# A change to a kernel

A Trainium2 kernel in Tile. Each change is traced through the code before it is run; then its result is given, and at the end why.

## The inputs

From the reference program:

~~~python
D_MODEL = 1024
BATCH = 1
SEQ = 512
DEPTH = 2
GRID_W = 64
CTX_LEN = 256
CHUNK = 64
GLA_HEADS = 4
GLA_DK = 64
GLA_DV = 128
GLA_GATE_RANK = 16
GLA_GATE_TAU = 16.0
ATT_Q_HEADS = 8
ATT_KV_HEADS = 2
ATT_HEAD_DIM = 64
ATT_GROUP = ATT_Q_HEADS // ATT_KV_HEADS
ROPE_AXIS_DIM = ATT_HEAD_DIM // 2
ROPE_THETA = 10000.0
Q_BLOCK = 128
HGRN_HEADS = 8
HGRN_DF = 128
HGRN_DV = D_MODEL // HGRN_HEADS
D_FF = ((8 * D_MODEL + 3 * 256 - 1) // (3 * 256)) * 256
EVEN_SIZES = (GLA_HEADS * GLA_DK, GLA_HEADS * GLA_DK, GLA_HEADS * GLA_DV, GLA_HEADS * GLA_DV, 2 * GLA_GATE_RANK,
              ATT_Q_HEADS * ATT_HEAD_DIM, ATT_KV_HEADS * ATT_HEAD_DIM, ATT_KV_HEADS * ATT_HEAD_DIM)
ODD_SIZES = (HGRN_HEADS * HGRN_DF,) * 3 + (HGRN_HEADS * HGRN_DV,) * 2
EVEN_MIX = GLA_HEADS * GLA_DV + ATT_Q_HEADS * ATT_HEAD_DIM
ODD_MIX = HGRN_HEADS * HGRN_DV
DEPTH_2 = 1
N_BRANCHES = 2
EPS = 1e-6
F32 = jnp.float32
DN_HEADS = 8
DN_DK = 128
DN_DV = 128
DN_CONV = 5
DN_CHUNK = 64
def setup_inputs(seed=0):
    out = dict(first_inputs(seed))
    for name, value in second_inputs(seed + 1).items():
        if name != "x":
            out[name + "_2"] = value
    return out
def setup_inputs(seed=0):
    import zlib
    import numpy as np
    out = dict(_drawn_inputs(seed))
    spreads = {}
    factors = {'norm_post_mix': 2.925,
     'norm_pre_ffn': 2.74,
     'norm_post_ffn': 3.254,
     'gla_b_gate': 5.496,
     'gla_out_norm': 4.129,
     'att_q_norm': 8.0,
     'att_k_norm': 8.0,
     'hgrn_lower_bounds': 8.0,
     'hgrn_out_norm': 4.314,
     'ctx_2': 3.491,
     'ada_b_2': 3.054,
     'norm1_g_2': 7.563,
     'norm2_g_2': 4.283,
     'dn_norm_g_2': 8.0,
     'q_a_norm_g_2': 8.0,
     'kv_a_norm_g_2': 8.0,
     'q_norm_g_2': 8.0,
     'k_norm_g_2': 8.0}
    for name, (base, spread) in spreads.items():
        noise = np.random.default_rng([zlib.crc32(name.encode()), seed]).standard_normal(out[name].shape)
        drawn = base * np.exp(spread * noise) if base else spread * noise
        out[name] = jnp.asarray(drawn.astype(out[name].dtype))
    for name, factor in factors.items():
        out[name] = (out[name] * factor).astype(out[name].dtype)
    return out
~~~

## The kernel

This version passes the check below. Parts that the changes do not touch are left out, as marked.

~~~python
import math
from itertools import chain
from contextlib import ExitStack, contextmanager
import numpy as np
import concourse.bass as bass
import concourse.tile as tile
from concourse import mybir
FT = mybir.dt.float32
FR = mybir.dt.float32r
I32 = mybir.dt.int32
U32 = mybir.dt.uint32
U8 = mybir.dt.uint8
# ... lines 13 to 17 left out
KT = 8
CTX = 256
LAT = 512
TOK = CTX + LAT
FF = 2816
NF = FF // 128
# ... lines 24 to 34 left out
def blocks_of(t0, t1):
    n = t1 - t0
    if n <= 512:
        return [(t0, t1)]
    h = n // 2
    return [(t0, t0 + h), (t0 + h, t1)]
# ... lines 41 to 51 left out
class Scratch:
# ... lines 53 to 61 left out
    def ring(self, name, n, *shape):
        if name not in self.rings:
            self.rings[name] = [[self.take(*shape) for _ in range(n)], 0]
# ... lines 65 to 81 left out
        self.chunks, self.of = [], []
# ... lines 83 to 103 left out
class Builder:
    def __init__(self, tc, aps, es):
# ... lines 106 to 117 left out
        self.pp, self.banks = None, {}
        self.st, self.tp = "st", Temps(self)
        self.psum(mm=4, st=2, mod=2)
# ... lines 121 to 159 left out
    def on(self, st="st", temps=None):
        was = self.st, self.tp
        self.st, self.tp = st, temps or self.tp
        yield
        self.st, self.tp = was
    def psum(self, **tags):
        self.pes.close()
        self.pp = self.pes.enter_context(self.tc.tile_pool(name="pp", bufs=1, space=PS))
        self.banks = tags
    def bank(self, tag="mm"):
        w = 1024 if tag.endswith("2") else 512
        return self.pp.tile([128, w], FT, name=tag, tag=tag, bufs=self.banks[tag])
# ... lines 172 to 175 left out
    def sbank(self):
        return self.bank(self.st)
# ... lines 178 to 184 left out
    def lo_engine(self, psum=False):
        self.rr += 1
        return self.nc.gpsimd if (self.rr % 3 == 0 and not psum) else self.nc.vector
# ... lines 188 to 198 left out
    def split(self, hi, lo, src, psum=False):
        self.nc.scalar.copy(hi, src)
        self.lo_engine(psum).tensor_sub(lo, src, fview(hi))
    def ws(self, w, unit, kt, x, blocks, evac):
        self.ws_jobs(w, unit, kt, [(x, t0, t1, evac) for t0, t1 in blocks])
    def ws_jobs(self, w, unit, kt, jobs):
        parts = w.get(unit)
        for x, t0, t1, evac in jobs:
            evac(self.products(parts, kt, x, t0, t1), t0, t1)
    def products(self, w, kt, x, t0, t1):
        nc = self.nc
        (wh, wl), (xh, xl) = w, x
        ps = self.bank()[:, :t1 - t0]
# ... lines 212 to 217 left out
    def by_block(self, w, units, kt, x, blocks, evac, then=None, first=None):
# ... lines 219 to 221 left out
        for t0, t1 in blocks:
            for i, p in enumerate(parts):
                evac(i, self.products(p, kt, x, t0, t1), t0, t1)
            if then:
                then(t0, t1)
    def ast(self, w, units, kt, n, x, toks, evac):
# ... lines 228 to 235 left out
        for t in toks:
            ps = self.bank()
# ... lines 238 to 242 left out
            evac(ps[:, :n], t)
    def rstd(self, out, acc, mean, blocks, lhsT=None, refine=False):
        nc = self.nc
        lhsT = self.ones if lhsT is None else lhsT
        for t0, t1 in blocks:
            ps = self.sbank()[:, :t1 - t0]
# ... lines 249 to 251 left out
    def rsqrt(self, r, ps, mean, refine):
        nc = self.nc
        nc.scalar.activation(r, ps, AF.Ln, scale=mean, bias=self.eps[:r.shape[0]])
        nc.scalar.activation(r, r, AF.Exp, scale=-0.5, bias=0.0)
        if refine:
            n = r.shape[1]
            v = self.tp.get("sg1")[:r.shape[0], :n]
            t = self.tp.get("sg2")[:r.shape[0], :n]
            nc.vector.tensor_scalar(v, ps, mean, EPS, op0=OP.mult, op1=OP.add)
            nc.vector.scalar_tensor_tensor(t, r, -0.5, r, op0=OP.mult, op1=OP.mult)
            nc.vector.tensor_mul(t, t, v)
            nc.vector.scalar_tensor_tensor(r, t, 1.5, r, op0=OP.add, op1=OP.mult)
    def log1pexp(self, x, n, bias=0.0):
        nc = self.nc
        t = self.tp.get("sg1")[:x.shape[0], :n]
        nc.scalar.activation(t, x, AF.Abs, bias=bias)
        nc.scalar.activation(t, t, AF.Exp, scale=-1.0, bias=0.0)
        nc.scalar.activation(t, t, AF.Ln, bias=1.0)
        return t
    def sigmoid(self, x, n):
        nc = self.nc
        t = self.log1pexp(x, n)
        m = self.tp.get("sg2")[:, :n]
        nc.vector.scalar_tensor_tensor(m, x, 0.0, t, op0=OP.min, op1=OP.subtract)
        nc.scalar.activation(m, m, AF.Exp)
        return m
    def silu(self, out, x, n):
        self.nc.vector.tensor_mul(out, x, self.sigmoid(x, n))
    def cond(self, name, cols):
        nc = self.nc
        z = self.cp.tile([128, KT, 32], FT, name=name)
        nc.vector.memset(z, 0.0)
        for s in range(2):
            x = self.v(cols[s])
            nc.vector.tensor_mul(z[:, :, s], x, self.sigmoid(x, KT))
        return z
    def mods(self, out, z, w, bias, groups, tile=None, rows=1):
        nc = self.nc
# ... lines 290 to 296 stand in the diff
                        r = min(rows, KT - k)
                        t = tile()[:, :4 * n * r]
                        src = w[:, g, k:k + r].rearrange("p k h c -> p (k h c)") if n == 512 else w[:, g, k, h // n]
                        nc.sync.dma_start(t, src)
                        t = t.rearrange("p (k h q c) -> p k h q c", k=r, q=4, c=256)
                    for q in range(4):
                        nc.tensor.matmul(ps[32 * q:32 * q + 32, h:h + n], z[:, k, :], t[:, k % rows, :, q, :],
                                         start=k == 0, stop=k == KT - 1)
                    if k < KT - 1 or h + n < 512:
# ... lines 306 to 312 stand in the diff
            dst = out[:, 16 * g:16 * g + 16, :].rearrange("p (q j) s -> p j q s", q=4)
            b = bias[:, 16 * g:16 * g + 16].rearrange("p (q j) -> p j q", q=4)
            for s in range(2):
                nc.vector.tensor_add(dst[:, :, :, s], src[:, :, :, s], b)
            yield
    def fill(self, pieces, n=KT):
        for _ in range(n):
            next(pieces, None)
    def mod_tile(self):
        return self.cp.tile([128, 48, 2], FT, name="mod", tag="mod", bufs=2)
    def coefs(self, name, gain, mod, m, plus_one):
        out = self.cp.tile([128, 2, KT], FT, name=name)
        for s in range(2):
            self.nc.vector.scalar_tensor_tensor(out[:, s, :], mod[:, 8 * m:8 * m + 8, s], 1.0 if plus_one else 0.0,
                                                self.v(gain), op0=OP.add, op1=OP.mult)
        return out
    def square_into(self, acc, src, first):
        nc = self.nc
        if first:
            nc.scalar.activation(acc, src, AF.Square)
        else:
            t = self.tmp(src.shape[1])
            nc.scalar.activation(t, src, AF.Square)
            nc.vector.tensor_add(acc, acc, t)
    def prenorm(self, x, segs, h, T):
        self.prenorm_apply(x, segs, h, self.prenorm_stats(x, [s[:2] for s in segs], T))
    def prenorm_stats(self, x, segs, T):
        R = self.stat("R", T)
        for t0, t1 in segs:
            self.sum_squares(x, R, t0, t1)
        return R
    def any_tmp(self, n):
        self.tr += 1
        return self.tp.get(("sg1", "sg2")[self.tr % 2])[:, :n]
    def norm_engine(self):
        self.nr += 1
        return self.nc.vector if self.nr % 2 else self.nc.gpsimd
    def sum_squares(self, x, R, t0, t1):
        nc = self.nc
        ps = self.sbank()[:, :t1 - t0]
# ... lines 353 to 355 left out
            nc.tensor.matmul(ps, self.ones, t, start=k == 0, stop=k == KT - 1)
        self.rsqrt(R[:, t0:t1], ps, 1.0 / D, False)
    def prenorm_apply(self, x, segs, h, R):
        nc = self.nc
        hi, lo = h
        for k in range(KT):
            for t0, t1, A, B in segs:
                t = self.any_tmp(t1 - t0)
                if k % 3 == 1:
                    self.norm_engine().tensor_mul(t, x[:, k, t0:t1], R[:, t0:t1])
                    nc.scalar.activation(hi[:, k, t0:t1], t, AF.Identity, scale=A[:, k:k + 1], bias=B[:, k:k + 1])
                    nc.scalar.activation(t, t, AF.Identity, scale=A[:, k:k + 1], bias=B[:, k:k + 1])
                    self.norm_engine().tensor_sub(lo[:, k, t0:t1], t, fview(hi[:, k, t0:t1]))
                else:
                    nc.vector.scalar_tensor_tensor(t, x[:, k, t0:t1], A[:, k:k + 1], R[:, t0:t1], op0=OP.mult, op1=OP.mult)
                    nc.scalar.activation(hi[:, k, t0:t1], t, AF.Identity, bias=B[:, k:k + 1])
                    nc.vector.scalar_tensor_tensor(lo[:, k, t0:t1], t, B[:, k:k + 1], fview(hi[:, k, t0:t1]),
                                                   op0=OP.add, op1=OP.subtract)
    def postnorm(self, x, y, acc, R, t0, t1, C):
        nc = self.nc
        self.rstd(R, acc, 1.0 / D, [(t0, t1)])
        for k in range(KT):
            nc.vector.scalar_tensor_tensor(y[:, k, t0:t1], y[:, k, t0:t1], C[:, k:k + 1], R[:, t0:t1], op0=OP.mult, op1=OP.mult)
            self.norm_engine().tensor_add(x[:, k, t0:t1], x[:, k, t0:t1], y[:, k, t0:t1])
        self.sum_squares(x, R, t0, t1)
    def norms(self, x, y, acc, T, C, post, pre=None, h=None):
        R = self.stat("R", T)
        def then(t0, t1):
            self.postnorm(x, y, acc, R, t0, t1, post[t0])
            if pre:
                self.prenorm_apply(x, [(t0, t1, *pre[t0])], h, R)
        return R, then
    def out_proj(self, ap, o, y, acc, blks, load, then):
        nc = self.nc
        w = Weights(self, ap, [1024] * KT)
        def evac(n):
            def ev(ps, t0, t1):
                nc.scalar.copy(y[:, n, t0:t1], ps)
                self.square_into(acc[:, t0:t1], ps, n == 0)
            return ev
        for n in range(KT - 3):
            self.ws(w, n, KT, o, blks, evac(n))
        self.by_block(w, range(KT - 3, KT), KT, o, blks, lambda i, *a: evac(KT - 3 + i)(*a), then, load)
    def ffn(self, l, h, y, acc, groups, blks, T, then, early=None):
        nc = self.nc
        wgu = Weights(self, self.a[f"fgu{l}"], [1024] * 2 * NF)
        wd = Weights(self, self.a[f"fd{l}"], [n * 128 for n in groups for _ in range(KT)])
        base = 0
        for gi, n in enumerate(groups):
            ah, al = self.pair(T, n, small=True)
            for j in range(n):
                act = {}
                def ev(i, ps, t0, t1):
                    if i == 0:
                        act[t0] = s = self.sigmoid(ps, t1 - t0)
                        nc.vector.tensor_mul(s, s, ps)
                    else:
                        s = act[t0]
                        nc.vector.tensor_mul(s, s, ps)
                        self.split(ah[:, j, t0:t1], al[:, j, t0:t1], s)
                u = 2 * (base + j)
                if u == 0:
                    self.by_block(wgu, (0, 1), KT, h, blks, ev)
                else:
                    for i in range(2):
                        self.ws(wgu, u + i, KT, h, blks, lambda *a: ev(i, *a))
            last = gi == len(groups) - 1
            if last and early:
                early()
            def evac(o):
                def ev(ps, t0, t1):
                    if gi == 0:
                        nc.scalar.copy(y[:, o, t0:t1], ps)
                    else:
                        nc.vector.tensor_add(y[:, o, t0:t1], y[:, o, t0:t1], ps)
                    if last:
                        self.square_into(acc[:, t0:t1], y[:, o, t0:t1], o == 0)
                return ev
            cut = KT - 3 if last else KT
            for o in range(cut):
                self.ws(wd, gi * KT + o, n, (ah, al), blks, evac(o))
            if last:
                self.by_block(wd, range(gi * KT + cut, gi * KT + KT), n, (ah, al), blks, lambda i, *a: evac(cut + i)(*a), then)
            base += n
class Recurrence:
    def __init__(self, b, scale):
        self.b, self.scale = b, scale
    def exp(self, t):
        self.b.nc.scalar.activation(t, t, AF.Exp, scale=self.scale, bias=0.0)
    def cumsum(self, G, g):
        nc = self.b.nc
        nc.vector.memset(G[:, :, 0:1], 0.0)
        for c in range(G.shape[1]):
            nc.vector.tensor_tensor_scan(G[:, c, 1:129], self.b.ones, g[:, c, :], 0.0, op0=OP.mult, op1=OP.add)
    def level(self, size, G, q, ks, c0, Q, K):
        nc = self.b.nc
        n, nb = Q.shape[1], 64 // size
        def halves(t):
            return t.rearrange("p c (n h b) -> p c n h b", h=2, b=size)
        Gf = halves(G[0][:, c0:c0 + n, 1:129])
        Gx = halves(G[1][:, c0:c0 + n, 0:128])
        midf = Gf[:, :, :, 0, size - 1:size].to_broadcast([128, n, nb, size])
        midb = Gx[:, :, :, 1, 0:1].to_broadcast([128, n, nb, size])
        q2, k2 = halves(Q), halves(K)
        nc.vector.tensor_sub(q2[:, :, :, 1, :], Gf[:, :, :, 1, :], midf)
        nc.vector.tensor_sub(q2[:, :, :, 0, :], midb, Gx[:, :, :, 0, :])
        nc.gpsimd.tensor_sub(k2[:, :, :, 0, :], midf, Gf[:, :, :, 0, :])
        nc.gpsimd.tensor_sub(k2[:, :, :, 1, :], Gx[:, :, :, 1, :], midb)
        self.exp(Q)
        self.exp(K)
        nc.vector.tensor_mul(Q, Q, q)
        if ks[0] is ks[1]:
            nc.gpsimd.tensor_mul(K, K, ks[0])
        else:
            for h in range(2):
                nc.vector.tensor_mul(k2[:, :, :, h, :], k2[:, :, :, h, :], halves(ks[h])[:, :, :, h, :])
    def scores(self, sc, G, q, ks, c0, rows, A, beside=None):
        b, nc = self.b, self.b.nc
        n, w = q.shape[1], 64 * q.shape[1]
        hf = (slice(0, 64), slice(64, 128))
        D = [sc.ring(f"D{r}", 1, n, 64) for r in range(len(rows))]
        def operands(size):
            K = sc.ring("K", 2, n, 128)
            if not size:
                nc.gpsimd.tensor_add(K, ks[0], ks[1])
                return K, q
            Q = sc.ring("Q", 2, n, 128)
            self.level(size, G, q, ks, c0, Q, K)
            return K, Q
        sizes = LEVELS + (0,)
        ahead = operands(sizes[0])
        for li in range(len(sizes)):
            K, Q = ahead
            if li + 1 < len(sizes):
# ... lines 490 to 499 stand in the diff
                        nc.tensor.matmul(out[r][hf[i], 64 * c:64 * c + 64], K[r0:r1, c, hf[i]],
                                         Q[r0:r1, c, hf[1 - i if li == 0 else i]], start=True, stop=True)
            for r, p in enumerate(out):
                src = shaped(p, (n, 64))
                if li == 0:
                    for i in range(2):
                        nc.scalar.copy(A[r][hf[i], :, hf[1 - i]], src[hf[i]])
                elif li == 1:
                    nc.scalar.copy(D[r], src)
                else:
                    nc.vector.copy_predicated(D[r], b.masks[:, li, None, :].to_broadcast([128, n, 64]), src)
        for r, d in enumerate(D):
            for i in range(2):
                nc.scalar.copy(A[r][hf[i], :, hf[i]], d[hf[i]])
    def q_in(self, d, out, G, q):
        nc = self.b.nc
        if d == 0:
            nc.scalar.activation(out, G[:, :, 1:129], AF.Exp, scale=self.scale, bias=0.0)
        else:
            nc.vector.tensor_sub(out, G[:, :, 128:129].to_broadcast(list(out.shape)), G[:, :, 0:128])
            self.exp(out)
        nc.vector.tensor_mul(out, out, q)
    def k_out(self, d, out, G, k):
        nc = self.b.nc
        if d == 1:
            nc.scalar.activation(out, G[:, :, 0:128], AF.Exp, scale=self.scale, bias=0.0)
        else:
            nc.gpsimd.tensor_sub(out, G[:, :, 128:129].to_broadcast(list(out.shape)), G[:, :, 1:129])
            self.exp(out)
        nc.vector.tensor_mul(out, out, k)
    def decay(self, sc, name, G):
        eg = sc.ring(name, 2, 6, 1)
        self.b.nc.scalar.activation(eg, G[:, :, 128:129], AF.Exp, scale=self.scale, bias=0.0)
        return eg
    def states(self, d, sc, G, k, eg, rows, vals, need):
        b, nc = self.b, self.b.nc
        order = (0, 1, 2, 3, 4, 5) if d == 0 else (1, 0, 5, 4, 3, 2)
        S, prev = {}, None
        for i0 in (0, 3 if d == 0 else 2):
# ... lines 539 to 543 left out
            pz = b.sbank()
# ... lines 545 to 547 left out
            ps = b.sbank()
            for c in cs:
                for r, (r0, r1) in enumerate(rows):
# ... lines 551 to 562 left out
        S[order[5]] = prev
        return S
def layer0_mixer(b, H, fill):
    nc = b.nc
    ident = b.ident
    blks = blocks_of(0, TOK)
# ... lines 569 to 574 left out
    b.psum(mm=4, st=2, mod=2)
    PA, PB, W1, W2 = b.slab("PA"), b.slab("PB"), b.slab("W1", True), b.slab("W2", True)
    q = [PA.take(6, 128) for _ in range(2)]
    k = [PA.take(6, 128) for _ in range(2)]
    aq = [PA.take(TOK) for _ in range(4)]
# ... lines 580 to 583 left out
    sog = [W1.take(TOK) for _ in range(4)]
    sc = Scratch(W1, W2)
    rec = Recurrence(b, 1.0 / 16.0)
    for c in range(3):
        def ev(ps, t):
            nc.vector.tensor_copy(V[:, t // 128, 224 * c:224 * c + 224], ps)
        b.ast(wt, (2 * c, 2 * c + 1), KT, 224, H, [128 * i for i in range(6)], ev)
    for i0, n in ((0, 4), (4, 2)):
        pz = b.sbank()
# ... lines 593 to 598 left out
    def gates(t, d):
        g = sc.ring("g", 1, 6, 128)
        bias = b.v("gla_b")[:, 2 * d + t:2 * d + t + 1]
        for t0, t1 in blks:
            n = t1 - t0
            ps = b.sbank()[:, :n]
# ... lines 605 to 612 left out
    def norm_rope(src, gain):
        acc, R = b.stat("acc", TOK), b.stat("R", TOK)
        nc.scalar.activation(acc, src, AF.Square)
        b.rstd(R, acc, 1.0 / 64, blks, ones64, True)
        nc.vector.scalar_tensor_tensor(src, src, gain, R, op0=OP.mult, op1=OP.mult)
        ps = b.sbank()
        lat = src[:, CTX:TOK]
        nc.tensor.matmul(ps, rot, lat, start=True, stop=True)
# ... lines 621 to 624 left out
    def proj(u, dst, scale=1.0):
        def ev(ps, t0, t1):
            nc.scalar.activation(dst[:, t0:t1], ps, AF.Copy, scale=scale)
        b.ws(wf, u, KT, H, blks, ev)
    def gate(t):
        def ev(ps, t0, t1):
            b.silu(sog[t][:, t0:t1], ps, t1 - t0)
        b.ws(wf, 9 + t, KT, H, blks, ev)
# ... lines 633 to 642 left out
    b.psum(ga=2, sc2=2, po=1, mod=1)
    b.weights(wcap=1024, nspl=0)
    fr = b.wp.tile([128, 6144], FR, name="fr")
    more = Slab(b.wp.tile([128, 2048], FT, name="more"))
# ... lines 647 to 651 left out
    with b.on("po"):
# ... lines 653 to 655 left out
def gla(b, sc, rec, o, q, k, V, G, sog):
    nc = b.nc
    rows = ((0, 64), (64, 128))
    def flat(t):
        return t.rearrange("p c i -> p (c i)")
    def states(t):
        eg = [rec.decay(sc, f"eg{d}", G[t][d]) for d in range(2)]
        return [rec.states(d, sc, G[t][d], k[t], eg[d], rows,
                           lambda c, r: V[:, c, 128 * (2 * t + r):128 * (2 * t + r) + 128], range(6)) for d in range(2)]
    def scores(t, c0):
        qc, kc = q[t][:, c0:c0 + 3, :], k[t][:, c0:c0 + 3, :]
        A = [sc.ring("A", 4, 3, 128) for _ in range(2)]
        rec.scores(sc, G[t], qc, (kc, kc), c0, rows, A)
# ... lines 669 to 673 left out
    def out(t, c0, S, A, qi):
        for r in range(2):
            h = 2 * t + r
            rs = slice(64 * r, 64 * r + 64)
            ps = b.bank("ga")[:, :384]
# ... lines 679 to 692 left out
    for t in range(2):
        S = states(t)
        for c0 in (0, 3):
            out(t, c0, S, *scores(t, c0))
def att(b, sc, o, aq, ak, V, fr, fill):
# ... lines 698 to 710 left out
        lo = b.sp.tile([128, TOK], FR, name="R", tag="R", bufs=1)
# ... lines 712 to 719 left out
    for t in range(4):
        QS, ahead = ahead, queries(t + 1) if t < 3 else None
        for t0 in range(0, TOK, 128):
# ... lines 723 to 725 left out
            def then(pt, t=t, tq=tq, pts=pts, nk=nk):
                pts.append(pt)
                if len(pts) < 2:
                    return
                po = b.bank("po")[:, :128]
                for c in range(nk):
                    for r, rs in enumerate(hf):
                        nc.tensor.matmul(po[rs, :], V[:, c, 512 + 64 * r:576 + 64 * r], pts[r][c],
                                         start=c == 0, stop=c == nk - 1)
                nc.scalar.copy(o[:, 4 + t, tq], po)
# ... lines 736 to 739 left out
class Softmax:
    def __init__(self, b, sc, npt, scale=None):
        self.b, self.sc, self.scale, self.npt, self.way = b, sc, scale, npt, []
    def push(self, qk, nk, then, scale=None):
# ... lines 744 to 749 left out
        p = b.bank("sc2")
# ... lines 751 to 761 left out
        self.way.append((p, P, v, nk, then))
        if rest:
            rest()
    def pop(self):
        nc = self.b.nc
        p, P, v, nk, then = self.way.pop(0)
        t = self.sc.ring("PT", self.npt, 768)
        nb, w = v.shape[1:]
        for c in range(nk):
            o = 128 * c if nb == 1 else 512 * (c // 3) + 128 * (c % 3)
            nc.tensor.transpose(p[:, o:o + 128], P[:, 128 * c:128 * c + 128], self.b.ident)
        nc.scalar.copy(shaped(t[:, :128 * nk], (nb, w)), v)
        return lambda: then([t[:, 128 * c:128 * c + 128] for c in range(nk)])
    def flush(self):
        while self.way:
            self.pop()()
def split_all(b, o, n):
    hi, lo = b.pair(n)
    for k in range(KT):
        b.split(hi[:, k, :], lo[:, k, :], o[:, k, :])
    return hi, lo
def first_block_0(b):
    nc = b.nc
    b.mark("0 pre")
    room = [b.slot("wm") for _ in range(3)]
    x = b.feats("x", TOK)
    nc.sync.dma_start(x, b.a["x"])
    z = b.z1 = b.cond("z1", ("c", "cc"))
    mod, b.mod1 = b.mod_tile(), b.mod_tile()
    wm, mb = b.a["mod0"], b.v("mb0")
    first = b.mods(mod, z, wm, mb, (0,), iter(room).__next__, 3)
    b.fill(first, KT - 1)
    blks = [(0, CTX), (CTX, TOK)]
    R = b.prenorm_stats(x, blks, TOK)
    b.fill(first)
    def pre(A, m, mod):
        return {t0: (A[:, s, :], mod[:, 8 * m:8 * m + 8, s]) for t0, s in ((0, 1), (CTX, 0))}
    def post(C):
        return {0: C[:, 1, :], CTX: C[:, 0, :]}
    h = b.pair(TOK)
    c = pre(b.coefs("A1", "pre_mix0", mod, 1, True), 0, mod)
    b.prenorm_apply(x, [(t0, t1, *c[t0]) for t0, t1 in blks], h, R)
    b.load_masks()
    o = layer0_mixer(b, h, chain(b.mods(mod, z, wm, mb, (1, 2)), b.mods(b.mod1, z, b.a["mod1"], b.v("mb1"), range(3))))
    b.mark("0 out")
    b.psum(mm=4, st=2, mod=2)
    h = split_all(b, o, TOK)
    b.dump("o0", o)
    y, x = b.feats("y", TOK), b.feats("x", TOK)
    acc = b.stat("acc", TOK)
    A = b.coefs("A2", "pre_ffn0", mod, 4, True)
    C = b.coefs("C1", "post_mix0", mod, 2, False)
    _, then = b.norms(x, y, acc, TOK, C, post(C), pre(A, 3, mod), h)
    b.out_proj(b.a["w0o"], h, y, acc, blks, lambda: nc.sync.dma_start(x, b.a["x"]), then)
    b.dump("xm0", x)
    b.mark("0 ffn")
    y = b.feats("y", TOK)
    acc = b.stat("acc", TOK)
    A = b.coefs("A3", "pre_mix1", b.mod1, 1, True)
    C = b.coefs("C2", "post_ffn0", mod, 5, False)
    nxt = []
    def early():
        nxt.extend(b.pair(TOK))
    R, then = b.norms(x, y, acc, TOK, C, post(C), pre(A, 0, b.mod1), nxt)
    b.ffn(0, h, y, acc, G0, blks, TOK, then, early)
    b.dump("xf0", x)
    return x, nxt
def layer1_mixer(b, H, o, rest, fill):
    nc = b.nc
    blks = blocks_of(0, TOK)
    lat = [(CTX, TOK)]
    wf = Weights(b, b.a["w1f"], [1024] * 32)
    wt = Weights(b, b.a["w1t"], [1024] * 8)
    sc = Scratch(b.slab("SA"), b.slab("SB"), b.slab("SC", True), rest)
    rec = Recurrence(b, 1.0)
    lb = b.v("lbs").rearrange("p (d l h) -> p d l h", d=2, l=2)
    lw = b.cp.tile([128, 6, 16], FT, name="lw")
    def w3(i):
        return lw[:, i, :].rearrange("p (d h) -> p d h", d=2)
    mx, e0, e1, la, lc, ld = (w3(i) for i in range(6))
    nc.vector.tensor_max(mx, lb[:, :, 0, :], lb[:, :, 1, :])
    nc.vector.tensor_sub(e0, lb[:, :, 0, :], mx)
    nc.vector.tensor_sub(e1, lb[:, :, 1, :], mx)
# ... lines 845 to 853 left out
    b.psum(mm=3, sc=2, ss=2, mod=1)
    toks = [128 * i for i in range(6)]
    Vs = {}
    def project(h, out):
        if h % 2 == 0:
            V = Vs[h // 2] = sc.ring("V", 2, 6, 256)
            def ev(ps, t):
                nc.scalar.copy(V[:, t // 128, :], ps)
            b.ast(wt, (h, h + 1), KT, 256, H, toks, ev)
            yield
        q, sog = sc.ring("q", 2, 4, 128), sc.ring("sog", 2, 512)
        def ev(ps, t0, t1):
            b.silu(flat(q), ps, 512)
        b.ws(wf, 4 * h, KT, H, lat, ev)
        yield
        G, ks = [], []
        for d in range(2):
            g, k, Gd = shaped(b.stat("acc", TOK), (6, 128)), sc.ring(f"k{d}", 2, 6, 128), sc.ring(f"G{d}", 2, 6, 129)
            a_, c_, d_ = (t[:, d, h:h + 1] for t in (la, lc, ld))
            def ev(ps, t0, t1):
                n = t1 - t0
                e = b.log1pexp(ps, n)
                ls = b.tmp(n)
                nc.vector.scalar_tensor_tensor(ls, ps, 0.0, e, op0=OP.min, op1=OP.subtract)
                m = b.tp.get("sg2")[:, :n]
                nc.vector.tensor_sub(m, ls, ps)
                nc.scalar.activation(flat(k)[:, t0:t1], m, AF.Exp, bias=c_)
                e = b.log1pexp(ls, n, d_)
                m = b.tp.get("sg2")[:, :n]
                nc.vector.tensor_scalar(m, ls, d_, 0.0, op0=OP.add, op1=OP.max)
                nc.vector.scalar_tensor_tensor(flat(g)[:, t0:t1], m, a_, e, op0=OP.add, op1=OP.add)
            b.ws(wf, 4 * h + 1 + d, KT, H, blks, ev)
# ... lines 886 to 889 left out
        def ev(ps, t0, t1):
            b.silu(sog, ps, 512)
        b.ws(wf, 4 * h + 3, KT, H, lat, ev)
        out += (q, sog, G, ks)
    def scan(h, beside, q, sog, G, ks):
# ... lines 895 to 897 left out
        with b.on("ss"):
            S = [rec.states(d, sc, G[d], ks[d], eg[d], ((0, 128),), lambda c, r: V[:, c, v0:v0 + 128], range(2, 6))
# ... lines 900 to 906 left out
        ps = b.bank("ss")
# ... lines 908 to 912 left out
        sq, R = flat(sc.ring("K", 2, 4, 128)), flat(sc.ring("Q", 2, 4, 128))
# ... lines 914 to 919 left out
    for _ in project(0, cur):
        pass
    for h in range(8):
# ... lines 923 to 932 left out
        for _ in ahead or ():
            pass
        cur = nxt
def first_block_1(b, x, h):
    nc = b.nc
    b.mark("1 pre")
    mod, b.mod2 = b.mod1, b.mod_tile()
    blks = [(0, CTX), (CTX, LAT)]
    def m(i, s=0):
        return mod[:, 8 * i:8 * i + 8, s]
    def both(*a):
        return {t0: a if len(a) > 1 else a[0] for t0, _ in blks}
# ... lines 945 to 951 left out
    b.st = "sc"
# ... lines 953 to 956 left out
    A = b.coefs("A4", "pre_ffn1", mod, 4, True)
    C = b.coefs("C3", "post_mix1", mod, 2, False)
    _, then = b.norms(x, y, acc, LAT, C, both(C[:, 0, :]), both(A[:, 0, :], m(3)), h)
    b.out_proj(b.a["w1o"], h, y, acc, blks, lambda: nc.sync.dma_start(x, kept), then)
# ... lines 961 to 964 left out
    C = b.coefs("C4", "post_ffn1", mod, 5, False)
    R, then = b.norms(x, y, acc, LAT, C, both(C[:, 0, :]))
    ctx = []
    b.ffn(1, h, y, acc, G1, blks, LAT, then, lambda: ctx.append(second_context(b)))
    b.st = "st"
    b.dump("xf1", x)
    return x, R, ctx[0]
def second_context(b):
    nc = b.nc
    mod = b.mod2
    A = b.coefs("A5", "norm1", mod, 1, True)
    xs = b.slot("xc")
    xc, R = shaped(xs[:, 0:2048], (KT, CTX)), xs[:, 2048:2304]
# ... lines 978 to 981 left out
    b.prenorm_apply(xc, [(0, CTX, A[:, 1, :], mod[:, 0:8, 1])], hc, R)
    return A, hs, hc
class Base:
    N = 12
    def __init__(self, b, sc):
# ... lines 987 to 992 left out
        for rows in self.rows_out:
            ap = rows[0:1, 0:1]
# ... lines 995 to 1004 left out
    def invert(self, M, T, V):
# ... lines 1006 to 1008 left out
        Q, R = (sc.ring(n, 1, 16, 16)[0:nb] for n in ("Qb", "Rb"))
# ... lines 1010 to 1019 left out
        for rows, x, out in zip(self.rows_out, (R, Q), (T, V)):
            self.move(True, rows, x)
            for p in range(2):
                self.move(False, rows, out, p)
class Delta:
    def __init__(self, b, sc, nt, name):
        self.b, self.sc, self.nt, self.T, self.n, self.name = b, sc, nt, 128 * nt, 2 * nt, name
# ... lines 1027 to 1029 left out
    def rows(self, kr, tmp):
        b, nc, sc, T, n, nt = self.b, self.b.nc, self.sc, self.T, self.n, self.nt
        A, Bt = slice(64, 80), slice(96, 112)
        dns, dtb = b.dns, b.v("dt_bias")
        RT, C = tmp.take(T), tmp.take(nt, 128)
# ... lines 1035 to 1048 left out
        t = [b.tmp(T) for _ in range(2)]
# ... lines 1050 to 1057 left out
        for row, w_tot, w_g in ((32, 1, 2), (64, 3, 4)):
# ... lines 1059 to 1066 left out
        ps = b.sbank()[:, :16 * n]
# ... lines 1068 to 1070 left out
        ps = b.sbank()[:, :T]
# ... lines 1072 to 1094 left out
        b, nc, T = self.b, self.b.nc, self.T
# ... lines 1096 to 1106 left out
        b, nc, T = self.b, self.b.nc, self.T
        sq, R = b.tmp(T), b.tmp(T)
        nc.scalar.activation(sq, x, AF.Square)
        b.rstd(R, sq, 1.0, [(0, T)])
        nc.vector.scalar_tensor_tensor(x, x, scale, R, op0=OP.mult, op1=OP.mult)
    def prepare(self, h, k, v, q, M, Zb, T, V):
# ... lines 1113 to 1117 left out
        def new():
            return shaped(b.sbank()[:, :2 * nt * 64], (2, nt, 64))
        Z = self.ring("Z", 1, 2, nt, 64)
        M, Zb, T, V = (t.rearrange("p (d t) i -> p d t i", d=2) for t in (M, Zb, T, V))
# ... lines 1122 to 1150 left out
        pk = shaped(b.sbank()[:, :self.T], (nt, 128))
# ... lines 1152 to 1155 left out
        pv = shaped(b.sbank()[:, :self.T], (nt, 128))
# ... lines 1157 to 1189 left out
        pw = [shaped(b.sbank()[:, :2 * nt * 64], (nt, 2, 64)) for _ in range(2)]
# ... lines 1191 to 1198 left out
class Scan:
    def __init__(self, b, sc, dc, dl):
        self.b, self.sc, self.dc, self.dl = b, sc, dc, dl
        self.ve = [sc.take(2, 2, 128) for _ in range(2)]
        for t in self.ve:
            b.nc.gpsimd.memset(t, 0.0)
    def run(self, lat, ctx, S, beside=None):
        b, nc, sc, dl = self.b, self.b.nc, self.sc, self.dl
        S = [list(S or (None, None)), [None, None]]
        O = dl.ring("O", 1, dl.nt, 128) if lat else None
        for s in range(0 if lat else 4, dl.n):
# ... lines 1210 to 1216 left out
            A = shaped(b.sbank()[:, :256], (2, 128))
# ... lines 1218 to 1234 left out
            if on:
                B = shaped(b.sbank(), (4, 128))
# ... lines 1237 to 1248 left out
            if lat:
                h, V, W, vs, kt, q, AT = lat
                A = shaped(b.sbank()[:, :256], (2, 128))
# ... lines 1252 to 1262 left out
        po = None
        if lat:
            po = b.sbank()
            for t in range(dl.nt):
                nc.tensor.transpose(po[:, 128 * t:128 * t + 128], O[:, t, :], b.ident)
        return S[1], po
def latent_norm(b, raw, gain, T, kept, t0):
    nc = b.nc
    acc, R = b.tp.get("sg1")[:, :T], b.tmp(T)
# ... lines 1272 to 1277 left out
def second_block(b, x, R, ctx):
# ... lines 1279 to 1286 left out
    mod = b.mod2
    def m(i, s=0):
        return mod[:, 8 * i:8 * i + 8, s]
    A2 = b.coefs("A6", "norm2", mod, 4, True)
# ... lines 1291 to 1294 left out
    b.prenorm_apply(x, [(t0, t0 + CTX, A[:, 0, :], m(0)) for t0 in (0, CTX)], hx, R)
    b.mark("2 lat")
    b.psum(mm=3, iv=2, rc=3)
# ... lines 1298 to 1310 left out
    def both(unit, dst_c, dst_l):
        def ev(dst):
            return lambda ps, t0, t1: nc.scalar.copy(dst, ps)
        jobs = [(hc, 0, CTX, ev(dst_c))] if dst_c is not None else []
        b.ws_jobs(w, unit, KT, jobs + [(hx, 0, LAT, ev(dst_l))])
    with b.on("iv"):
# ... lines 1317 to 1319 left out
        kv = [tmp.take(TOK) for _ in range(2)]
# ... lines 1321 to 1324 left out
        tq = [tmp.take(LAT) for _ in range(3)]
# ... lines 1326 to 1328 left out
        dc.rows(kr[:, :CTX], tmp)
        tmp = Scratch(Slab(sl[2].t))
        tmp.take(TOK)
        dl.rows(kr[:, CTX:], tmp)
# ... lines 1333 to 1335 left out
    def project(h):
# ... lines 1337 to 1346 left out
        b.ws(w, 8 + 4 * h, KT, hx, [(0, LAT)], lambda ps, t0, t1: dl.conv(l[2], ps, h, nc.vector))
        yield
        def ev(ps, t0, t1):
            zs = b.tmp(LAT)
            b.silu(zs, ps, LAT)
            nc.sync.dma_start(zs_kept[:, h, :], zs)
        b.ws(w, 9 + 4 * h, KT, hx, [(0, LAT)], ev)
# ... lines 1354 to 1361 left out
        M, Zb, T, V = (sc.ring(n, k, base.N, 64) for n, k in (("M", 2), ("Zb", 1), ("T", 1), ("VT", 1)))
# ... lines 1363 to 1372 left out
    def finish(lat, ctx, S, beside=None):
        b.mark(f"2 S{lat[0] if lat else 0}")
        S, po = scan.run(lat, ctx, S, beside)
# ... lines 1376 to 1378 left out
        if lat:
            h = lat[0]
            sq, R = b.stat("acc", LAT), b.stat("R", LAT)
            nc.scalar.activation(sq, po, AF.Square)
            b.rstd(R, sq, 1.0 / 128, [(0, LAT)])
            zs = shaped(dl.ring("O", 1, 4, 128).rearrange("p t i -> p (t i)"), (LAT,))
            nc.sync.dma_start(zs, zs_kept[:, h, :])
            nc.vector.scalar_tensor_tensor(sq, po, b.v("dn_norm"), R, op0=OP.mult, op1=OP.mult)
            nc.vector.tensor_mul(sq, sq, zs)
            nc.sync.dma_start(ya_kept[:, h, :], sq)
        return S
    g_kept = b.dp.tile([128, 2 * KT, LAT], FT, name="gk")
    wg = Weights(b, b.a["w2g"], [1024] * 16)
    def gates():
        for i in range(2 * KT):
            def ev(ps, t0, t1):
                t = b.sigmoid(ps, LAT)
                nc.sync.dma_start(g_kept[:, i, :], t)
            b.ws(wg, i, KT, hx, [(0, LAT)], ev)
            yield
    more = gates()
    def stage(st, f, *args):
        with b.on(st):
            return f(*args)
    made, low, ctx, S = {}, {}, None, None
    for h in range(-2, 8):
        steps = project(h + 2) if h + 2 < 8 else iter(())
        def ahead():
            x = stage("mm", next, steps, None)
            if x:
                made[h + 2] = x
        lat = stage("iv", invert, h, low.pop(h)[1]) if h >= 0 else None
        if 0 <= h + 1 < 8:
            low[h + 1] = stage("mm", lower, h + 1, *made.pop(h + 1))
        for _ in range(5):
            ahead()
        for i in range((2, 2, 2, 2, 1, 1, 0, 0)[h] if h >= 0 else 0):
            next(more, None)
        ctx = stage("iv", invert, h + 1, low[h + 1][0]) if 0 <= h + 1 < 8 else None
        if h >= -1:
            S = stage("rc", finish, lat, ctx, S, ({6: (5,), 7: (0, 1, 3, 5, 6)}.get(h, ()), lambda: next(more, None)))
# ... lines 1420 to 1426 stand in the diff
    fr = b.slot("lat", FR)
    ck = (shaped(fr[:, 0:1536], (2, TOK)), shaped(fr[:, 1536:3072], (2, TOK)))
    cq = (shaped(fr[:, 3072:4608], (3, LAT)), shaped(fr[:, 4608:6144], (3, LAT)))
    sc = Scratch(b.slab("mb"), b.slab("mc"))
    rot = b.const("rot_m", [128], tag="c_rot_a")
    rope = b.const("rope_m", [2, LAT], tag="rope")
    for i in range(2):
        t = sc.ring("P", 2, TOK)
        nc.sync.dma_start(t, kv_kept[:, i, :])
        b.split(ck[0][:, i, :], ck[1][:, i, :], t)
    for i in range(3):
        t = sc.ring("P", 2, TOK)[:, :LAT]
        nc.sync.dma_start(t, q_kept[:, i, :])
        b.split(cq[0][:, i, :], cq[1][:, i, :], t)
    ya = [b.slot(n, FR, True) for n in ("yhi", "ylo")]
    rest = [Slab(t[:, KT * LAT:]) for t in ya]
    ya = [shaped(t[:, :KT * LAT], (KT, LAT)) for t in ya]
    fs = Scratch(Slab(b.wp.tile([128, 2048], FR, name="more")), *rest, Slab(b.slot("ma", FR)))
    def roped(t):
        ps = b.sbank()
        nc.tensor.matmul(ps, rot, t, start=True, stop=True)
        u = b.tmp(LAT)
# ... lines 1449 to 1455 stand in the diff
    nc.scalar.activation(ksq, krope, AF.Square)
    nc.vector.tensor_scalar(kg, krope, b.v("kn")[:, 1:2], None, op0=OP.mult)
    roped(kg[:, CTX:])
    wq = Weights(b, b.a["w2uq"], [384] * 12, 384)
    wk = Weights(b, b.a["w2ukv"], [512, 256, 256] * 4, 256)
    gq, gk = b.v("qn"), b.v("kn")
    def load_split(kept_, y):
        for k in range(KT):
            t = b.tmp(LAT)
            nc.sync.dma_start(t, kept_[:, k, :])
            b.split(y[0][:, k, :], y[1][:, k, :], t)
    def gated(w, n, y, i, then):
        def ev(ps, t0, t1):
            g, u = b.tp.get("sg1"), b.tmp(LAT)
            nc.sync.dma_start(g, g_kept[:, i, :])
            nc.vector.tensor_mul(u, g, ps)
            then(u)
        b.ws(w, n, KT, y, lb, ev)
    wa = Weights(b, b.a["w2a"], [1024] * 8)
    ua_kept = b.dp.tile([128, KT, LAT], FT, name="ua")
    def part_a(n):
        gated(wa, n, ya, n, lambda u: nc.sync.dma_start(ua_kept[:, n, :], u))
    pair = {}
    def project_pair(p):
        qr, sqr, V = sc.ring("qr", 1, LAT), sc.ring("sqr", 1, LAT), sc.ring("V", 2, 6, 256)
        def ev(ps, t0, t1):
            nc.scalar.activation(sqr, ps, AF.Square)
            nc.scalar.activation(qr, ps, AF.Copy, scale=gq[:, 1:2])
        b.ws(wq, 3 * p, 3, cq, lb, ev)
        roped(qr)
        def ev(ps, t):
            nc.vector.tensor_copy(V[:, t // 128, :], ps)
        b.ast(wk, (3 * p,), 2, 256, ck, [128 * i for i in range(6)], ev)
        return qr, sqr, V
    def project(h):
        p, e = divmod(h, 2)
        if e == 0:
            pair[p] = project_pair(p)
# ... lines 1494 to 1497 left out
        def ev(ps, t0, t1):
            nc.scalar.activation(sq, ps, AF.Square)
            nc.scalar.activation(qh, ps, AF.Copy, scale=gq[:, 0:1])
            nc.vector.scalar_tensor_tensor(ql, ps, gq[:, 0:1], fview(qh), op0=OP.mult, op1=OP.subtract)
        b.ws(wq, 3 * p + 1 + e, 3, cq, lb, ev)
        ps = b.sbank()[:, :4]
# ... lines 1504 to 1507 left out
        R = b.sp.tile([128, 2, 4], FT, name="qs", tag="qs", bufs=2)
# ... lines 1509 to 1516 left out
        def ev(ps, t0, t1):
            nc.scalar.copy(kn[:, t0:t1], ps)
        b.ws(wk, 3 * p + 1 + e, 2, ck, jb, ev)
# ... lines 1520 to 1533 left out
    def head(h, R, qk, V):
        y = sc.ring("y", 2, LAT)
        e = h % 2
        for t in range(4):
            tq = slice(128 * t, 128 * t + 128)
            def then(pt, t=t, tq=tq):
                po = b.bank("po")[:, :128]
                for c in range(6):
                    nc.tensor.matmul(po, V[:, c, 128 * e:128 * e + 128], pt[c], start=c == 0, stop=c == 5)
                nc.scalar.copy(y[:, tq], po)
# ... lines 1544 to 1553 left out
    b.st = "st"
    b.dump("yb", yb_kept)
    b.mark("2 merge")
    b.psum(gu2=2, mm=4)
    b.st = "mm"
# ... lines 1559 to 1569 left out
    return th, kept, mod, A2
def moe_block(b, th, kept, mod, A2):
    nc = b.nc
    blks = [(0, CTX), (CTX, LAT)]
    def m(i):
        return mod[:, 8 * i:8 * i + 8, 0]
# ... lines 1576 to 1584 left out
    h, rw, st = hs.take(KT, LAT), hs.take(KT, 16), hs.take(4, 1)
    nc.sync.dma_start(rw, b.a["router"])
    acc, R = b.stat("acc", LAT), b.stat("R", LAT)
    def evac(n):
        def ev(ps, t0, t1):
            nc.vector.scalar_tensor_tensor(x[:, n, t0:t1], ps, m(2)[:, n:n + 1], x[:, n, t0:t1], op0=OP.mult, op1=OP.add)
            b.square_into(acc[:, t0:t1], x[:, n, t0:t1], n == 0)
        return ev
# ... lines 1593 to 1602 left out
    def logits(t0, t1):
        ts = range(t0 // 128, t1 // 128)
        pl = [b.bank()[:, :16] for _ in ts]
# ... lines 1606 to 1609 left out
    def affinities(ts, pl):
        s, g = st[:, ts[0]:ts[-1] + 1, :], e[:, ts[0]:ts[-1] + 1, :]
# ... lines 1612 to 1618 left out
        pa = b.bank()
# ... lines 1620 to 1622 left out
    for n in range(KT - 3):
        b.ws(w, n, KT, th, blks, evac(n))
    b.by_block(w, range(KT - 3, KT), KT, th, blks, lambda i, *a: evac(KT - 3 + i)(*a), norm)
    for l in [logits(*blk) for blk in blks]:
# ... lines 1627 to 1640 left out
    pn = shaped(b.bank()[:, :64], (4, 16))
# ... lines 1642 to 1646 left out
class Experts:
# ... lines 1648 to 1651 left out
    def by_token(self, h):
        b, nc, (hi, lo) = self.b, self.b.nc, self.ht
        for k in range(KT):
            ps = b.bank()
# ... lines 1656 to 1665 left out
    def gather(self, g):
# ... lines 1667 to 1674 left out
        for k in range(0, KT, 2):
            ps = shaped(b.bank(), (2, 256))
# ... lines 1677 to 1681 left out
    def scatter(self, p):
        b, nc = self.b, self.b.nc
        sel = b.any_tmp(512)
        ps, pg = b.bank(), b.bank()
# ... lines 1686 to 1703 left out
    def load(self, ap, off, rows, w, parts=None):
        t = self.b.slot("we")[:, :rows * 2 * w]
        r0 = 0
        for n in parts or (rows,):
# ... lines 1708 to 1710 left out
        return shaped(t, (rows, 2, w))
    def pair(self, p):
        b, nc, x, gate = self.b, self.b.nc, self.x, self.gate
        hT = b.mp.tile([128, 11, 128], FT, name="hT", tag="hT")
        for c, f0, nf in ((0, 0, 6), (1, 6, 5)):
            ps = []
            w = 64 * nf
            for mat in ("wg2", "wu2"):
                pb = shaped(b.bank("gu2"), (2, 512))
# ... lines 1720 to 1733 left out
            for g0 in range(0, nf, 4):
                n = min(4, nf - g0)
                pt = b.bank()
                for f in range(n):
                    nc.tensor.transpose(pt[:, 128 * f:128 * f + 128], hid[:, 128 * (g0 + f):128 * (g0 + f) + 128], b.ident)
                nc.scalar.copy(hT[:, f0 + g0:f0 + g0 + n, :], shaped(pt[:, :128 * n], (n, 128)))
        sel = self.scatter(p)
        for c in range(2):
            last = p == 7 and c == 1
            pd = b.bank()
            for f in range(11):
                if f in (0, 6):
                    n = 11 - f if f else 6
                    wd = self.load(b.a["wd2"][p], 11264 * c + 1024 * f, n, 512, (n - 2, 2) if last and f else None)
                for e in range(2):
                    nc.tensor.matmul(pd[64 * e:64 * e + 64, :], hT[:, f, 64 * e:64 * e + 64], wd[:, f % 6, e, :],
                                     start=f == 0, stop=f == 10)
            yh = b.sp.tile([128, 512], FR, name="t1", tag="t1", bufs=2)
            yl = b.sp.tile([128, TOK], FR, name="R", tag="R", bufs=1)[:, :512]
            nc.scalar.activation(yh, pd, AF.Copy, scale=gate)
            nc.vector.scalar_tensor_tensor(yl, pd, gate, fview(yh), op0=OP.mult, op1=OP.subtract)
            for j in range(4):
                k = 4 * c + j
                po = b.bank()
                for i, a in enumerate((yh, yl)):
                    nc.tensor.matmul(po, a[:, 128 * j:128 * j + 128], sel, start=i == 0, stop=i == 1)
                nc.vector.scalar_tensor_tensor(x[:, k, :], po, self.m5[:, k:k + 1], x[:, k, :], op0=OP.mult, op1=OP.add)
                if p == 7:
                    nc.sync.dma_start(b.a["out"][:, k, :], x[:, k, :])
VEC = {}
# ... lines 1764 to 1791 left out
def shape_consts():
# ... lines 1793 to 1803 left out
    row = np.repeat(np.arange(8), 64).astype(np.float32)
# ... lines 1805 to 1813 left out
    for li, s in enumerate(LEVELS):
        m[:, li, :] = ((i[:, None] // (2 * s)) == (j[None, :] // (2 * s))) & ((i[:, None] // s) != (j[None, :] // s))
# ... lines 1816 to 1830 left out
    for li, s in enumerate(LEVELS[1:]):
        m[:, li] = ((p // (2 * s)) == (f // (2 * s))) & ((p // s) != (f // s))
# ... lines 1833 to 1838 left out
def pack(inp):
    I = {k: np.asarray(v) for k, v in inp.items()}
# ... lines 1841 to 1871 left out
    o, _ = VEC["dt_bias"]
    v[64:80, o] = I["dt_bias_2"][0].reshape(-1)
    o, _ = VEC["a_log"]
# ... lines 1875 to 1944 left out
~~~

## The check

Each version is built for the chip and then run in the instruction-level simulator with its race detector on. The run must end, and the outputs must be finite and agree with the reference within bounds. A version can fail by a data race, a semaphore race, a deadlock, NaN or inf, wrong values, a read of memory that it has not written, or a refusal by the build. The simulator fills memory that was never written with NaN and refuses most reads of bytes that still belong to an earlier tile. Tile gives a tile its slot at its first write; tiles of one tag take their slots in the order in which the code first writes them, while other ready work may be reordered; a deadlock over slots is found when the kernel is built.

## Change 1, to the kernel above

~~~diff
--- before.py
+++ after.py
@@ -290,7 +290,7 @@
         tile = tile or (lambda: self.wp.tile([128, self.wcap], FT, name="wraw", tag="wraw", bufs=self.nraw))
         n = min(self.wcap, 2048) // 4
         for g in groups:
-            ps = self.bank("mod")
+            ps = self.bank("mod" if "mod" in self.banks else "po")
             for h in range(0, 512, n):
                 for k in range(KT):
                     if k % rows == 0:
@@ -306,7 +306,7 @@
                         yield
             sb = Temps(self).get("t1")
             nc.scalar.copy(sb, ps)
-            pt = self.bank("mod")
+            pt = self.bank("mod" if "mod" in self.banks else "po")
             for j in range(4):
                 nc.tensor.transpose(pt[:, 128 * j:128 * j + 128], sb[:, 128 * j:128 * j + 128], self.ident)
             src = pt.rearrange("p (j q s) -> p j q s", j=4, q=4)
@@ -490,10 +490,8 @@
                 ahead = operands(sizes[li + 1])
             if beside:
                 beside()
-            if li % 2 == 0:
-                ps = [b.sbank() for _ in rows]
-            o = w * (li % 2)
-            out = [p[:, o:o + w] for p in ps]
+            ps = b.sbank()
+            out = [ps[:, w * r:w * r + w] for r in range(len(rows))]
             for c in range(n):
                 for r, (r0, r1) in enumerate(rows):
                     for i in range(2):
@@ -1420,7 +1418,7 @@
     b.dump("ya", ya_kept)
     b.mark("2 mla")
     yb_kept = b.dp.tile([128, KT, LAT], FT, name="yb")
-    b.psum(mm=3, sc2=2, po=1)
+    b.psum(mm=2, sc2=2, po=2)
     b.weights(wcap=1024)
     hf = (slice(0, 64), slice(64, 128))
     lb, jb = [(0, LAT)], blocks_of(0, TOK)
@@ -1449,7 +1447,7 @@
         nc.vector.tensor_mul(u, ps, rope[:, 1, :])
         nc.vector.tensor_mul(t, t, rope[:, 0, :])
         nc.vector.tensor_add(t, t, u)
-    b.st = "mm"
+    b.st = "po"
     krope, ksq, kg = sc.ring("kn", 2, TOK), sc.take(TOK), sc.take(TOK)
     for p in hf:
         nc.sync.dma_start(krope[p], kr_kept)
~~~

### Trace

1. The diff, hunk by hunk.
- `mods`, `ps`: tag "mod" if the current `banks` has it, else "po".
- `mods`, `pt`: the same choice.
- `scores`: one `b.sbank()` per level for all of `rows`, and `out[r]` is columns `w*r` to `w*r+w` of it. Before, each `r` had its own bank, shared by two levels.
- `second_block`, MLA phase: `b.psum(mm=2, sc2=2, po=2)` replaces `mm=3, sc2=2, po=1`.
- MLA phase: `b.st = "po"` replaces "mm", so `sbank()` draws from "po".

2. The two `mods` hunks. Where "mod" is in `banks` (`mm=4, st=2, mod=2`; `ga=2, sc2=2, po=1, mod=1`; `mm=3, sc=2, ss=2, mod=1`) the tag is unchanged. Where it is absent, the old `self.banks[tag]` with "mod" would have raised, so the passing version never reaches these lines in such a phase. The diff adds no call of `mods` or `fill`. The "po" branch is never taken.

3. `scores`, shapes for the GLA call. `gla` has `rows = ((0, 64), (64, 128))` and `qc = q[t][:, c0:c0 + 3, :]`, so `n = 3` and `w = 64 * 3 = 192`. `out[0] = ps[:, 0:192]` and `out[1] = ps[:, 192:384]`, which is 384 of 512 fp32 columns, inside one 2 KiB bank. No access is out of bounds.

4. `scores`, shapes for the HGRN call. `q` is `sc.ring("q", 2, 4, 128)`, so `n` is at most 4 and `w` at most 256. The call itself is left out; the printed `states` call uses `((0, 128),)`. With one row range `out[0] = ps[:, 0:256]`, a fresh bank per level, and only one row tile writes it.

5. Slots in `scores`. Each level now takes one bank and releases it after its `nc.scalar.copy` or `copy_predicated` readers. Before, two banks were live across two levels for GLA. In `gla` the printed code leaves `b.st` to the caller, and the line that sets it for `gla` is left out. One live tile per level needs no more slots than two did. In HGRN, `beside()` runs before `ps = b.sbank()` and the previous level's readers are already issued by then, so the tile waits only on earlier-written tiles whose readers depend on nothing later. No slot cycle follows.

6. Written-bits in the shared bank. Every matmul is `start=True, stop=True`:
`nc.tensor.matmul(out[r][hf[i], 64 * c:64 * c + 64], K[r0:r1, c, hf[i]], ...)`.
The Trainium skill, page "PSUM — Partial Sum Buffer", states that `first_mm` clears bits and not data over the bank and the written quadrants. Nothing accumulates here, so the later clears leave the earlier results readable. All 128 partitions by 384 columns are written before the reads: `i` covers both halves, `c` covers 0 to 2, `r` covers both column ranges. No unwritten byte is read.

7. Row tiles in the shared bank, GLA, level `li = 0`, `c = 0`, in issue order:
- `r=0, i=0`: operands `K[0:64]`, `Q[0:64]`, output partitions 0 to 63, columns 0 to 63.
- `r=0, i=1`: operands on partitions 0 to 63, output partitions 64 to 127, columns 0 to 63.
- `r=1, i=0`: operands `K[64:128]`, `Q[64:128]`, output partitions 0 to 63, columns 192 to 255.
- `r=1, i=1`: operands on partitions 64 to 127, output partitions 64 to 127, columns 192 to 255.
For `c = 1` the columns are 64 to 127 and 256 to 319; for `c = 2`, 128 to 191 and 320 to 383. The pattern repeats on every level, the last (`size = 0`) included.

8. Which tiles these are. The Trainium skill, page "TensorE: Matmul & The Clock Gate", states that the row position comes from the start partition of `lhsT` and `rhs`, and that matmuls in distinct row groups run concurrently, starting a few nanoseconds apart. So `r=0` is row tile 0 and `r=1` is row tile 64. The first and third matmul both write quadrants 0 and 1 of the same bank; the second and fourth both write quadrants 2 and 3.

9. Does anything order them? The two writes of each pair touch disjoint columns, so no data dependency joins them. Both read `K` and `Q`, which are ready before the first starts. No instruction that waits stands between them; two TensorE instructions under Tile get queue order only. Matmuls start and end in program order, but their spans overlap across row tiles. The PSUM page cited in step 6 states that different row tiles cannot access one bank at the same time, that software must synchronise them, and that such writes into one bank and quadrant raised the collision error at four or more fp32 columns. Each matmul here writes 64 columns. The removed line `ps = [b.sbank() for _ in rows]` was what gave each row tile its own live tile and so its own bank. With it gone the unordered same-bank writes occur on the first GLA level of layer 0: a PSUM bank conflict.

10. Readers of the shared bank. `nc.scalar.copy(A[r]...)` and `copy_predicated(D[r], ...)` read the tile the matmuls write. All matmuls of the level are issued before these reads, and Tile serialises same-bank accesses of two engines within a tensor. Both readers of one level are on one engine. This place is safe.

11. MLA bank count. `mm=2` gives 2 banks, `sc2=2` at 1024 columns gives 4, `po=2` gives 2: 8 banks, as 3+4+1 was before.

12. MLA slots. In the printed lines, "po" now serves `roped`'s `ps`, `b.sbank()[:, :4]` in `project`, and `po` in `head`. In the printed lines each is written and read out before the next is taken: `nc.vector.tensor_mul(u, ps, rope[:, 1, :])`, `nc.scalar.copy(y[:, tq], po)`. "mm" serves `products` and `ast`, where each bank goes straight to `evac`. Parts of `project` and the head loop are left out. The printed lines hold no more than one tile of either tag at a time, against two slots each.

13. Weighing. The `mods` hunks are inert, and the MLA re-split fits and shows no slot cycle. The one fault found is in step 9: matmuls from row tiles 0 and 64 write the same bank and quadrants back to back with only queue order between them, on every schedule, early in layer 0. The forecast is a failure by a PSUM bank conflict in the GLA `scores` matmuls.

Verdict before the run: it fails with a data race (chance of passing: 10 in 100).

### Result

The version failed with a data race.

~~~text
PsumBankConflict: PSUM bank conflict (core 0): PE WRITE(ga_1953) and the earlier PE WRITE(ga_1953) both use PSUM bank 0, partitions 0-31, and nothing orders them: the earlier instruction is PE instruction #1194 and engine PE is only synchronized with PE instructions through #1183. PSUM collision: two Tensor Engine matmuls from different row tiles (stationary operands at SBUF partitions 0 and 64, tiling mode 64x64) write the same PSUM bank quadrant (partitions 0-63 and 0-63) without ordering. The PE array runs different row tiles of one tiling mode concurrently; on trn2 this is NRT error 1004 (PSUM_COLLISION) at 4 or more fp32 columns per matmul and silently wrong sums at 1-2 columns.
Prior Instruction I-1954 :  PE Matmult wait:S[DVE_49]>=227 out=[dt.float32@ga_1953_set:[[512, 64], [1, 64]]] in=[dt.float32@U1_1869_set+3136:[[6144, 64], [1, 64]], dt.float32@U1_1869_set+2304:[[6144, 64], [1, 64]]] start_tensor_calc=True stop_tensor_calc=True tile_size=(64, 64) tile_position=(0, 0) 
Current Instruction I-1956 :  PE Matmult out=[dt.float32@ga_1953_set+192:[[512, 64], [1, 64]]] in=[dt.float32@U1_1869_set+396352:[[6144, 64], [1, 64]], dt.float32@U1_1869_set+395520:[[6144, 64], [1, 64]]] start_tensor_calc=True stop_tensor_calc=True tile_size=(64, 64) tile_position=(64, 0) 
~~~

## Trying a fix

Step 9 found it: I-1954 (tile_position (0, 0)) writes ga_1953 from its start and I-1956 (tile_position (64, 0)) at column 192, in partitions 0-63 of one bank. PE is synchronized only through #1183. Each row range needs its own live tile.

~~~diff
--- before.py
+++ after.py
@@ -491,6 +491,6 @@
             if beside:
                 beside()
-            ps = b.sbank()
-            out = [ps[:, w * r:w * r + w] for r in range(len(rows))]
+            ps = [b.sbank() for _ in rows]
+            out = [p[:, :w] for p in ps]
             for c in range(n):
                 for r, (r0, r1) in enumerate(rows):
~~~

Two live tiles occupy two banks, so the row tiles no longer meet. Banks are still fresh at every level. GLA now holds both "ga" slots per level; the next level's writes wait for copies that need nothing later, so no cycle appears. HGRN keeps one bank per level. The remaining risk is the MLA split with mm=2 and po=2, where some lines of project and the head loop are not printed and a second fault could show. Chance of passing: 88 in 100.

The patched version passed the check.

The pass bears out the cause: with `out = [p[:, :w] for p in ps]` each row tile writes its own tile. GLA gives up the single bank per level, and with it the spare "ga" slot for the next level. "Banks are still fresh at every level" holds for GLA only in the sense of new tiles: with `ga=2` the two banks are the same at every level. HGRN's one bank is likely, its call being unprinted. The patched version was not run on a chip.

## Why change 1 failed

The deciding rule stands in the message and in the Trainium skill, page "PSUM — Partial Sum Buffer": two matmuls from different row tiles of one tiling mode must not write one bank and quadrant without synchronisation, disjoint columns or not. Before the change, `ps = [b.sbank() for _ in rows]` protected these lines. A chip would be harmed too: at 64 fp32 columns per matmul, message and page both give error 1004.

The trace in hindsight. Step 9 decided it, on the row tiles that steps 7 and 8 listed.

Step 10 miscounts in "Both readers": at `li == 0` there are four `nc.scalar.copy` reads, two per row range. All four are on ScalarE, so its claim of one engine per level holds.

Steps 4, 5 and 12 rested on left-out lines. Step 2's claim that the "po" branch is never taken follows from the printed `self.banks[tag]`. The "ga" in the message's tile name settles step 5's doubt about `b.st` in `gla`. The patched version keeps the `mods` and MLA edits and passes with them, so the check found no second fault behind the first; no run tested either edit alone.

To carry over. When a change packs several matmul outputs into one PSUM tile, list each matmul's operand start partition and output partitions. Matmuls from different row tiles of one tiling mode that write the same quadrant need separate banks, or a wait or an explicit drain, even at disjoint columns.
